# A change to a kernel

A Trainium2 kernel in raw Bass. Each change is traced through the code before it is run; then its result is given, and at the end why.

## The inputs

From the reference program:

~~~python
D_MODEL = 1024
BATCH = 1
SEQ = 512
DEPTH = 2
N_MIXERS = 2
N_RET_LAYERS = (DEPTH + 1) // 2
N_CONV_LAYERS = DEPTH // 2
RET_HEADS = 4
RET_DK = 256
RET_DV = 512
RET_QK = RET_HEADS * RET_DK
RET_V = RET_HEADS * RET_DV
RET_IN = 2 * RET_QK + 2 * RET_V
RET_CHUNK = 128
ROPE_BASE = 10000.0
CONV_WIDTH = 31
MOE_GROUPS = 4
MOE_EXPERTS_PER_GROUP = 8
MOE_EXPERTS = MOE_GROUPS * MOE_EXPERTS_PER_GROUP
MOE_TOPK = 2
MOE_FF = 512
MOE_BLOCK = 128
NORM_EPS = 1e-6
kernel_name = "hybrid_retention_conformer_hmoe"
_drawn_inputs = setup_inputs
def setup_inputs(seed: int = 0) -> dict:
    key = jax.random.key(seed)
    ks = iter(jax.random.split(key, 32))
    D = D_MODEL
    f32 = jnp.float32
    def nrm(shape, scale):
        return jax.random.normal(next(ks), shape, f32) * scale
    x = jax.random.normal(next(ks), (BATCH, SEQ, D), f32)
    offs = jax.random.randint(next(ks), (BATCH, 1), 0, 1024, dtype=jnp.int32)
    positions = (jnp.arange(SEQ, dtype=jnp.int32)[None, :] + offs).astype(jnp.int32)
    return {
        "x": x,
        "positions": positions,
        "norm_mix_g": 1.0 + nrm((DEPTH, D), 0.01),
        "norm_ffn_g": 1.0 + nrm((DEPTH, D), 0.01),
        "ret_w_in": nrm((N_RET_LAYERS, D, RET_IN), D ** -0.5),
        "ret_head_g": 1.0 + nrm((N_RET_LAYERS, RET_V), 0.01),
        "ret_w_out": nrm((N_RET_LAYERS, RET_V, D), RET_V ** -0.5),
        "conv_w_pw1": nrm((N_CONV_LAYERS, D, 2 * D), D ** -0.5),
        "conv_b_pw1": nrm((N_CONV_LAYERS, 2 * D), 0.01),
        "conv_w_dw": nrm((N_CONV_LAYERS, CONV_WIDTH, D), CONV_WIDTH ** -0.5),
        "conv_b_dw": nrm((N_CONV_LAYERS, D), 0.01),
        "conv_ln_g": 1.0 + nrm((N_CONV_LAYERS, D), 0.01),
        "conv_ln_b": nrm((N_CONV_LAYERS, D), 0.01),
        "conv_w_pw2": nrm((N_CONV_LAYERS, D, D), D ** -0.5),
        "conv_b_pw2": nrm((N_CONV_LAYERS, D), 0.01),
        "moe_w_rg": nrm((DEPTH, D, MOE_GROUPS), D ** -0.5),
        "moe_b_rg": nrm((DEPTH, MOE_GROUPS), 0.01),
        "moe_w_re": nrm((DEPTH, D, MOE_EXPERTS), D ** -0.5),
        "moe_b_re": nrm((DEPTH, MOE_EXPERTS), 0.01),
        "moe_w_gate": nrm((DEPTH, MOE_EXPERTS, D, MOE_FF), D ** -0.5),
        "moe_w_up": nrm((DEPTH, MOE_EXPERTS, D, MOE_FF), D ** -0.5),
        "moe_w_down": nrm((DEPTH, MOE_EXPERTS, MOE_FF, D), MOE_FF ** -0.5),
        "final_norm_g": 1.0 + nrm((D,), 0.01),
    }
def setup_inputs(seed=0):
    import zlib
    import numpy as np
    out = dict(_drawn_inputs(seed))
    spreads = {}
    factors = {'ret_head_g': 12.794,
     'conv_b_pw1': 3.908,
     'conv_b_dw': 3.539,
     'conv_ln_g': 33.315,
     'conv_ln_b': 32.31,
     'conv_b_pw2': 21.432,
     'moe_b_rg': 15.118,
     'final_norm_g': 32.057,
     'norm_ffn_g': 5.572,
     'moe_b_re': 4.593}
    for name, (base, spread) in spreads.items():
        noise = np.random.default_rng([zlib.crc32(name.encode()), seed]).standard_normal(out[name].shape)
        drawn = base * np.exp(spread * noise) if base else spread * noise
        out[name] = jnp.asarray(drawn.astype(out[name].dtype))
    for name, factor in factors.items():
        out[name] = (out[name] * factor).astype(out[name].dtype)
    return out
~~~

## The kernel

This version passes the check below. Parts that the changes do not touch are left out, as marked.

~~~python
from contextlib import ExitStack
import numpy as np
import concourse.bass as bass
from concourse import mybir
ALU = mybir.AluOpType
ACT = mybir.ActivationFunctionType
F32 = mybir.dt.float32
F32R = mybir.dt.float32r
I32 = mybir.dt.int32
U32 = mybir.dt.uint32
AX = mybir.AxisListType.X
P = 128
S = 512
D = 1024
NT = S // P
KT = D // P
HEADS, DK, DV = 4, 256, 512
QK, RV = HEADS * DK, HEADS * DV
WIDTH = 31
PAD = WIDTH - 1
NG, NPG = 4, 8
NE = NG * NPG
FF = 512
NL = 2
EPS = 1e-6
BLK = 32
QW = D // 4
GRP = 8
NBLK = 72
BIG = 1.0e6
FAR = 1.0e30
SLOT = 4096
NSLOT = 6
NWT = 4
TILES = 8
C_ID, C_TRI, C_ONE, C_IOTA, C_MOD = 0, 128, 256, 384, 456
C_INV, C_QOFF, C_REV4, C_REV32, C_A = 584, 585, 586, 590, 622
C_EYE, C_HALVES, NCONST = 630, 662, 698
G_MIX, G_FFN, G_HEAD, B_PW1, B_DW, LN_G, LN_B, W_DW = 0, 16, 32, 48, 64, 72, 80, 88
G_ROWS = W_DW + KT * WIDTH
NPAR = G_ROWS + NL * KT
DEPTH = 3
LOOPED = NE // DEPTH * DEPTH
SPARE = 3 * DEPTH
ROUNDS = 2
HELD = (15, 13)
DVE_HOT = 5
DIAGS = 16
TWO_PI = 6.283185307179586
PI = 3.1415925
ROUND = 12582912.0
TURN = (6.28125, 0.0019350051879882812, 3.0199159819567e-07)
class Link:
    def __init__(self, eng, sem):
        self.eng, self.sem, self.n = eng, sem, 0
    def sent(self, ins):
        ins.then_inc(self.sem, 1)
        self.n = self.n + 1
    def wait(self):
        self.eng.wait_ge(self.sem, self.n)
    def done(self, ins):
        self.sent(ins)
        self.wait()
def program(nc, x_in, pos_in, const_in, decay_in, par_in, w_qk, w_v, w_g, w_out, w_pw1, w_pw2, b_pw2,
            w_router, b_router, w_gu0, w_gu1, w_down, g_final, tok_in, out):
    with ExitStack() as ctx:
        def sb(name, shape, dt=F32):
            return ctx.enter_context(nc.sbuf_tensor(name, shape, dt))
        def sem(name):
            return ctx.enter_context(nc.semaphore(name))
        def sems(name, n):
            return [sem(f"{name}{i}") for i in range(n)]
        def next_tensor():
            return -(-nc.sbuf_base // 32) * 32
        ps = ctx.enter_context(nc.psum_tensor("ps", [P, 8, 512], F32))
# ... lines 76 to 88 left out
        trig = sb("trig", [P, 2, S])
# ... lines 90 to 109 left out
        def over(name, shape, under, words):
            return nc.alloc_sbuf_tensor_at(name, shape, F32R, offset=under + 4 * words)
# ... lines 112 to 121 left out
        y_hi = over("y_hi", [P, QW], area_c_at, route_at)
        y_lo = over("y_lo", [P, QW], area_c_at, route_at + QW)
        slot_tok = over("slot_tok", [P, S], area_c_at, route_at + 2 * QW)
        ident = const[:, C_ID:C_ID + P]
        ones = const[:, C_ONE:C_ONE + P]
        eps = small[:, 0:1]
        ss = small[:, 4:8]
        rt = small[:, 8:12]
        rstd = small[:, 12:16]
# ... lines 131 to 134 left out
        xn = area_a[:, :].rearrange("p (i d) -> p i d", i=NT)
# ... lines 136 to 164 left out
        group_hot = room[:, 1768:1784].rearrange("p (i g) -> p i g", i=NT)
        pick, best, second, gate = (room[:, 1784 + 4 * n:1788 + 4 * n] for n in range(4))
        slot_of, first_slot = room[:, 1800:1808], room[:, 1808:1816]
        coef = coef_r[:, :, :].bitcast(F32)
        ranki, blki = room[:, 1816:1824].bitcast(I32), room[:, 1824:1832].bitcast(I32)
        count, blocks, upto = room[:, 1832:1864].bitcast(I32), room[:, 1864:1896], room[:, 1896:1928]
        places = [ring[:, n, :] for n in range(NSLOT)] + \
            [area_c[:, 0:SLOT], area_b[:, 0:SLOT], hT[:, :, :].rearrange("p k s -> p (k s)"), spare[:, :]]
        gfin = bias_2[:, :]
        hot_blocks = bias_2[:, S:S + (8 - DVE_HOT) * NBLK].rearrange("p (j b) -> p j b", b=NBLK)
        tok_number = trig[:, 0, :]
        slot_loaded = sems("slot_loaded", 3 * DEPTH + 1)
        x_loaded = sems("x_loaded", NT)
        const_loaded = sem("const_loaded")
        first_loaded = sem("first_loaded")
        decay_loaded = sem("decay_loaded")
        par_loaded = sem("par_loaded")
        router_loaded = sem("router_loaded")
        pos_loaded = sem("pos_loaded")
        gfin_loaded = sem("gfin_loaded")
        out_stored = sem("out_stored")
        dve_link = sem("dve_link")
        act_link = sem("act_link")
        root_ready = sem("root_ready")
        x_root_ready, x_scale_ready = sem("x_root_ready"), sem("x_scale_ready")
        xn_ready = sem("xn_ready")
        hT_mm = sem("hT_mm")
        hT_even = sem("hT_even")
        hT_odd = sem("hT_odd")
        hi_ready, lo_ready, tile_used = sem("hi_ready"), sem("lo_ready"), sem("tile_used")
        hThi_ready, hTlo_ready, oTlo_ready = sem("hThi_ready"), sem("hTlo_ready"), sem("oTlo_ready")
        combined = sem("combined")
        cum_ready = sem("cum_ready")
        idx_mm = sem("idx_mm")
        rstd_ready = sem("rstd_ready")
        slots_spread = sem("slots_spread")
        slots_hot = sem("slots_hot")
        rank_mm = sem("rank_mm")
        onehot_ready = sem("onehot_ready")
        logit_mm = sem("logit_mm")
        logitT_mm = sem("logitT_mm")
        logitT_ready = sem("logitT_ready")
# ... lines 207 to 209 left out
        rot_ready, sT_ready, on_ready, x_added = (
            sem(n) for n in ("rot_ready", "sT_ready", "on_ready", "x_added"))
# ... lines 212 to 224 left out
        def both(name):
            return sems(name, NL)
# ... lines 227 to 230 left out
        tok_loaded, slot_known, tok_hot, y_split, y_rounded, first_mm, second_mm, added = (
            both(n) for n in ("tok_loaded", "slot_known", "tok_hot", "y_split", "y_rounded", "first_mm", "second_mm", "added"))
# ... lines 233 to 236 left out
        def expert_base(l, s):
            return after_ret[s] + l * (16 * loads_of[s] + in_conv[s])
# ... lines 239 to 243 left out
        def diagonal(c, n):
            return diag[:, c, n, :] if n < DIAGS else diag_more[:, (n - DIAGS) * KT + c, :]
        def tile_column(output, k):
            return (k % 4) * D + (k // 4) * 512 if output else k * 512
        A, B = 0, 4
        block = ctx.enter_context(nc.Block())
        @block.sync
        def _(sp):
            def load_slot(s, w):
                sp.dma_start(places[s], w).then_inc(slot_loaded[s], 16)
# ... lines 254 to 269 left out
            def load_first(s, l):
                w, e = first_in[s]
                load_slot(s, w[l, e])
# ... lines 273 to 282 left out
            def first_experts(l, tiles):
                for s, (w, e) in enumerate(first_in[:6]):
                    if s < 4:
                        sp.wait_ge(lo_ready, tiles[s])
                    elif s == 4:
                        sp.wait_ge(tile_used, NWT + tiles[4])
                    load_slot(s, w[l, e])
# ... lines 290 to 361 left out
            for i in range(NT):
                sp.wait_ge(xn_ready, 4 * 3 + i + 1)
                sp.dma_start(out[i * P:(i + 1) * P, :], xn[:, i, :]).then_inc(out_stored, 16)
            sp.wait_ge(out_stored, 16 * NT)
        @block.gpsimd
        def _(pool):
            def split_lo(n, place, s, at):
                pool.wait_ge(hi_ready, n + 1)
                nc.gpsimd.tensor_tensor(w_lo[:, place, :], ring[:, s, at:at + 512],
                                        w_hi[:, place, :].bitcast(F32), ALU.subtract).then_inc(lo_ready, 1)
            with pool.Fori(0, HEADS) as h:
                for s in range(4):
                    for k in range(TILES):
                        split_lo(4 * TILES * h + (s * TILES + k), k % NWT, s, tile_column(s == 3, k))
            for l in range(NL):
                if l == 1:
                    for n in range(pw1_tiles + 2 * TILES):
                        split_lo(ret_tiles + n, n % NWT, n // TILES % 4, tile_column(False, n % TILES))
                pool.wait_ge(first_known[l], 1)
                for j in range(DVE_HOT, 8):
                    nc.gpsimd.tensor_scalar(hot_blocks[:, j - DVE_HOT, :], const[:, C_IOTA:C_IOTA + NBLK],
                                            first_slot[:, j:j + 1], None, ALU.is_equal).then_inc(pool_hot, 1)
                for j in range(DVE_HOT, 8):
                    pool.wait_ge(pool_hot, l * (8 - DVE_HOT) + (j - DVE_HOT + 1))
                    nc.gpsimd.tensor_tensor(
                        block_hot_r[:, :, j, :],
                        hot_blocks[:, j - DVE_HOT:j - DVE_HOT + 1, :].to_broadcast([P, 3, NBLK]),
                        coef[:, :, j:j + 1].to_broadcast([P, 3, NBLK]), ALU.mult).then_inc(spread_pool[l], 1)
                pool.wait_ge(idx_ready[l], 1)
                pool.wait_ge(tok_loaded[l], 16)
                total = pool.value_load(cum[0:1, NE:NE + 1], min_val=NE, max_val=NBLK - 1)
                with pool.Fori(0, total) as t:
                    pool.wait_ge(tok_hot[l], t + 1)
                    pool.nop(nofuse=True)
                    pool.tensor_copy(slot_now[:, :], slots[:, bass.ds(t, 1)]).then_inc(slot_known[l], 1)
                    pool.wait_ge(slot_known[l], t + 1)
                    pool.wait_ge(second_mm[l], t + 1)
                    pool.nop(nofuse=True)
                    nc.gpsimd.tensor_scalar(slot_tok[:, :], tok_number, slot_now[:, 0:1], None,
                                            ALU.is_equal).then_inc(tok_hot[l], 1)
        @block.scalar
        def _(act):
            link = Link(act, act_link)
            def norm_roots(n, x_ready):
                for i in range(NT):
                    x_ready(i)
                    link.done(nc.scalar.activation(xn[:, i, :], x[:, i, :], ACT.Square, accum_out=ss[:, i:i + 1]))
                    nc.scalar.activation(rt[:, i:i + 1], ss[:, i:i + 1], ACT.Sqrt, bias=eps,
                                         scale=1.0 / D).then_inc(root_ready, 1)
            def split_hi(n, place, s, at):
                act.wait_ge(tile_used, n + 1)
                nc.scalar.copy(w_hi[:, place, :], ring[:, s, at:at + 512]).then_inc(hi_ready, 1)
            def norm_hi(n, m, gain, tiles=range(KT)):
                for k in tiles:
                    act.wait_ge(hT_mm, KT * n + k + 1)
                    nc.scalar.activation(hT_hi[:, k, :], ps[:, k, :], ACT.Copy,
                                         scale=par[:, gain + k:gain + k + 1]).then_inc(hThi_ready, 1)
            def first_half(added, count):
                for i in range(NT):
                    act.wait_ge(added, count + i + 1)
                    link.sent(nc.scalar.activation(area_a[:, i * 512:(i + 1) * 512], x[:, i, 0:512], ACT.Square,
                                                   accum_out=ss_first[:, i:i + 1]))
                link.wait()
                link.done(nc.scalar.activation(ss_bias, ss_first, ACT.Identity, bias=eps, scale=1.0 / D))
            def turned_x(n, added, count):
                def turned(k):
                    act.wait_ge(hT_mm, KT * n + k + 1)
                    nc.scalar.copy(hT[:, k, :], ps[:, k, :]).then_inc(hT_even, 1)
                def second_half(i):
                    act.wait_ge(added, count + i + 1)
                    link.sent(nc.scalar.activation(area_a[:, 2048 + i * 512:2048 + (i + 1) * 512], x[:, i, 512:D],
                                                   ACT.Square, accum_out=ss[:, i:i + 1]))
                def root(i):
                    nc.scalar.activation(rt[:, i:i + 1], ss[:, i:i + 1], ACT.Sqrt, bias=ss_bias[:, i:i + 1],
                                         scale=1.0 / D).then_inc(root_ready, 1)
# ... lines 437 to 449 left out
            def expert_norm(l):
                nc.scalar.activation(small[:, 40:41], small[:, 0:1], ACT.Exp)
                act.wait_ge(rstd_ready, l + 1)
                for i in range(NT):
                    nc.scalar.activation(xn[:, i, :], x[:, i, :], ACT.Copy, scale=rstd[:, i:i + 1]) \
                        .then_inc(xn_ready, 1)
            def expert_blocks(l):
                act.wait_ge(exp_arg[l], 1)
                nc.scalar.activation(group_exp, group_exp, ACT.Exp).then_inc(exp_ready[l], 1)
                act.wait_ge(exp_arg[l], 2)
                nc.scalar.activation(expert_exp, expert_exp, ACT.Exp).then_inc(exp_ready[l], 1)
                act.wait_ge(slots_hot, l + 1)
                nc.scalar.copy(slot_hot_r[:, :, :].rearrange("p j (g s) -> p j g s", g=4),
                               hgT[:, :, :].unsqueeze(2).to_broadcast([P, 8, 4, BLK])).then_inc(slots_spread, 1)
                act.wait_ge(cum_ready, l + 1)
                total = act.value_load(cum[0:1, NE:NE + 1], min_val=NE, max_val=NBLK - 1)
                act.wait_ge(idx_ready[l], 1)
                with act.Fori(0, total) as t:
                    act.wait_ge(gu_mm[l], t + 1)
                    nc.scalar.activation(sg_e[:, :], ps[:, 2, 0:P], ACT.Silu).then_inc(silu_ready[l], 1)
                    act.wait_ge(y_mm[l], t + 1)
                    act.wait_ge(second_mm[l], t + 1)
                    nc.scalar.activation(y_hi[:, :], ps[:, 3, P:P + QW], ACT.Copy,
                                         scale=slots[:, bass.ds(t + NBLK, 1)]).then_inc(y_rounded[l], 1)
# ... lines 474 to 479 left out
                def split(s, first, last):
                    for k in range(first, last):
                        split_hi(4 * TILES * h + (s * TILES + k), k % NWT, s, tile_column(s == 3, k))
# ... lines 483 to 537 left out
            def split_conv(first, last):
                for n in range(first, last):
                    if n % TILES == 0:
                        s = n // TILES % 4
                        act.wait_ge(slot_loaded[s], expert_base(1, s) - in_conv[s] + (16 if n < pw1_tiles else 32))
                    split_hi(ret_tiles + n, n % NWT, n // TILES % 4, tile_column(False, n % TILES))
            split_conv(0, 2)
            nc.scalar.activation(small[:, 40:41], small[:, 0:1], ACT.Sqrt)
            norm_roots(1, lambda i: act.wait_ge(combined, i + 1))
            norm_hi(2, 1, G_MIX + KT, range(0, KT // 2))
            split_conv(2, NWT)
# ... lines 549 to 568 left out
            for c in range(4):
                act.wait_ge(shifted, c + 1)
                nc.scalar.activation(z_squares[:, c, :], z[:, c, :], ACT.Square).then_inc(squared, 1)
            act.wait_ge(conv_mm, 2)
            for c in (4, 5):
                nc.scalar.activation(z[:, c, :], ps[:, c, :], ACT.Identity,
                                     bias=par[:, B_DW + c:B_DW + c + 1]).then_inc(z_ready, 1)
            for c in (4, 5):
                act.wait_ge(z_ready, c + 1)
                nc.scalar.activation(z_squares[:, c, :], z[:, c, :], ACT.Square).then_inc(squared, 1)
            nc.scalar.activation(small[:, 40:41], small[:, 0:1], ACT.Sqrt)
            act.wait_ge(var_ready, 1)
# ... lines 581 to 588 left out
                act.wait_ge(zh_ready, k + 1)
                nc.scalar.copy(hT_hi[:, k, :], z[:, k, :]).then_inc(hThi_ready, 1)
            split_conv(pw1_tiles + NWT, pw1_tiles + 2 * TILES)
            nc.scalar.activation(small[:, 40:41], small[:, 0:1], ACT.Sqrt)
            first_half(x2_added, 0)
            turned_x(3, x2_added, NT)
            expert_norm(1)
            expert_blocks(1)
            nc.scalar.activation(small[:, 40:41], small[:, 0:1], ACT.Sqrt)
            norm_roots(3, lambda i: act.wait_ge(combined, NT + i + 1))
        @block.tensor
        def _(pe):
            def turn_norm(n):
                for i in range(NT):
                    pe.wait_ge(xn_ready, 4 * (n - 1) + i + 1)
                    for k in range(KT):
                        last = nc.tensor.transpose(ps[:, k, i * P:(i + 1) * P], xn[:, i, k * P:(k + 1) * P], ident)
                        if i == NT - 1:
                            last.then_inc(hT_mm, 1)
            def turn_x(added, count):
                for k in range(KT):
                    for i in range(NT):
                        if k == 0:
                            pe.wait_ge(added, count - NT)
                        elif k == KT // 2:
                            pe.wait_ge(added, count - NT + i + 1)
                        last = nc.tensor.transpose(ps[:, k, i * P:(i + 1) * P], x[:, i, k * P:(k + 1) * P], ident)
                    last.then_inc(hT_mm, 1)
            def stay_awake(bank, times):
                for _ in range(times):
                    nc.tensor.matmul(ps[:, bank, :], ident, const[:, 0:512], start=True, stop=True)
            def three(at, lhs, rhs, start, stop):
                nc.tensor.matmul(at, lhs[0], rhs[0], start=start, stop=False)
                nc.tensor.matmul(at, lhs[0], rhs[1], start=False, stop=False)
                return nc.tensor.matmul(at, lhs[1], rhs[0], start=False, stop=stop)
            def product(number, bank, weights_stand, operand=None, begin=True, last=True, tiles=range(TILES),
                        split=None, turned=None, done=None):
                tokens = operand or (hT_hi, hT_lo)
                for k in tiles:
                    w = (w_hi[:, k % NWT, :], w_lo[:, k % NWT, :])
                    pe.wait_ge(lo_ready, number(k) + 1)
                    if split is not None:
                        pe.wait_ge(hThi_ready, split[0] + k + 1)
                        pe.wait_ge(hTlo_ready, split[0] + k + 1)
                    if turned is not None:
                        pe.wait_ge(oT_ready, turned + (k + 1))
                        pe.wait_ge(oTlo_ready, turned + (k + 1))
                    row = k % 4 if operand else k
                    for m in range(4):
                        if split is not None and k == tiles[0] and 0 < m < split[1]:
                            pe.wait_ge(hTlo_ready, split[0] + m + 1)
                        cols = slice(m * P, (m + 1) * P)
                        start, stop = begin and k == tiles[0], last and k == tiles[-1]
                        if weights_stand:
                            ins = three(ps[:, bank + m, :], [t[:, cols] for t in w], [t[:, row, :] for t in tokens],
                                        start, stop)
                        else:
                            ins = three(ps[:, bank + m, :], [t[:, row, cols] for t in tokens], w, start, stop)
                        if done is not None and k == tiles[-1] and m < 3:
                            ins.then_inc(done, 1)
                    ins.then_inc(tile_used, 1)
            def pick_rows(l, t):
                pe.wait_ge(rows_known[l], t + 1)
                if not (isinstance(t, int) and t == 0):
                    pe.wait_ge(staged[l], t)
                for i in range(NT):
                    for g in range(4):
                        last = nc.tensor.matmul(ps[32 * g:32 * g + 32, 0, 0:QW], block_rows[:, i, :],
                                                xn[:, i, g * QW:(g + 1) * QW],
                                                start=(i == 0), stop=(i == NT - 1), tile_position=(0, 32 * g))
                last.then_inc(pick_mm[l], 1)
            def route(l):
                for k in range(KT):
                    pe.wait_ge(hT_odd if k % 2 else hT_even, 4 * l + k // 2 + 1)
                    at = 64 * (k % 2)
                    last = nc.tensor.matmul(ps[at:at + NG + NE, 0, :], wr[:, l, k, :], hT[:, k, :],
                                            start=(k < 2), stop=(k >= KT - 2), tile_position=(0, at))
                last.then_inc(logitT_mm, 1)
                pe.wait_ge(logitT_ready, l + 1)
                for i in range(NT):
                    last = nc.tensor.matmul(ps[:, 1, i * 64:i * 64 + NG + NE], logitsT[:, i * P:(i + 1) * P],
                                            const[0:64 + NG + NE, C_HALVES:C_HALVES + NG + NE], start=True, stop=True)
                last.then_inc(logit_mm, 1)
                stay_awake(4, 6)
                pe.wait_ge(onehot_ready, l + 1)
                nc.tensor.matmul(ps[:, 5, 0:9 * NE], counting[:, 0, :], onehot_r[:, :], start=True, stop=False)
                for j in range(8):
                    last = nc.tensor.matmul(
                        ps[:, 5, (j + 1) * NE:9 * NE].rearrange("p (r e) -> p r e", e=NE), counting[:, 1, :],
                        onehot_r[:, j * NE:(j + 1) * NE].unsqueeze(1).to_broadcast([P, 8 - j, NE]),
                        start=False, stop=(j == 7))
                last.then_inc(rank_mm, 1)
                stay_awake(4, 4)
                for i in range(NT):
                    pe.wait_ge(xn_ready, 4 * (2 * l) + i + 1)
                pick_rows(l, 0)
                pe.wait_ge(cum_ready, l + 1)
                after_first = pe.value_load(cum[0:1, 1:2], min_val=1, max_val=NBLK - 1)
                pe.wait_ge(slots_spread, l + 1)
                for j in range(8):
                    if j < DVE_HOT:
                        pe.wait_ge(spread_ready[l], j + 1)
                    else:
                        pe.wait_ge(spread_pool[l], j + 1 - DVE_HOT)
                    last = nc.tensor.matmul(ps[:, 1, 0:3 * NBLK].rearrange("p (q b) -> p q b", q=3), slot_hot_r[:, j, :],
                                            block_hot_r[:, :, j, :], start=(j == 0), stop=(j == 7))
                last.then_inc(idx_mm, 1)
                return after_first
            def put_rows(half, bank, done):
                for i in range(2):
                    cols = slice((2 * half + i) * P, (2 * half + i + 1) * P)
                    for n, part in enumerate((y_hi, y_lo)):
                        for g in range(4):
                            rows = slice(32 * g, 32 * g + 32)
                            last = nc.tensor.matmul(ps[:, bank + g, i * QW:(i + 1) * QW], slot_tok[rows, cols],
                                                    part[rows, :], start=(i == 0 and n == 0), stop=(i == 1 and n == 1),
                                                    tile_position=(32 * g, 0))
                last.then_inc(done, 1)
            def one_block(l, t, turns, s_gu0, s_gu1, s_down):
                gate_up = [places[s].rearrange("p (k w f) -> p k w f", k=KT // 2, w=2) for s in (s_gu0, s_gu1)]
                down = places[s_down].rearrange("p (k d) -> p k d", k=4)
                pe.wait_ge(hgT_ready[l], t + 1)
                for n, (s, done) in enumerate(((s_gu0, gu_half), (s_gu1, gu_mm))):
                    pe.wait_ge(slot_loaded[s], 16 * turns[n] + (expert_base(l, s) + 16))
                    for k in range(KT // 2):
                        for g in range(4):
                            last = nc.tensor.matmul(ps[32 * g:32 * g + 32, 2, 0:256], hgT[:, n * (KT // 2) + k, :],
                                                    gate_up[n][:, k, :, g * P:(g + 1) * P],
                                                    start=(n == 0 and k == 0), stop=(n == 1 and k == KT // 2 - 1),
                                                    tile_position=(0, 32 * g))
                    last.then_inc(done[l], 1)
                    if n == 0:
                        pe.wait_ge(y_split[l], t + 1)
                        pe.wait_ge(tok_hot[l], t + 1)
                        pe.wait_ge(added[l], 4 * t + 4)
                        put_rows(0, 4, first_mm[l])
                pick_rows(l, t + 1)
                pe.wait_ge(added[l], 4 * t + 6)
                put_rows(1, 4, second_mm[l])
                pe.wait_ge(aT_ready[l], t + 1)
                if s_down == SPARE:
                    pe.wait_ge(slot_loaded[SPARE], 16 * l + 16)
                else:
                    pe.wait_ge(slot_loaded[s_down], 16 * turns[1] + (expert_base(l, s_down) + 16))
                for k in range(4):
                    for g in range(4):
                        last = nc.tensor.matmul(ps[32 * g:32 * g + 32, 3, P:P + QW], aT_e[:, k * BLK:(k + 1) * BLK],
                                                down[:, k, g * 256:(g + 1) * 256],
                                                start=(k == 0), stop=(k == 3), tile_position=(0, 32 * g))
                last.then_inc(y_mm[l], 1)
            def experts(l, after_first):
                with pe.Fori(0, after_first) as t:
                    one_block(l, t, (0, 0), 0, 1, SPARE)
                with pe.Fori(0, LOOPED // DEPTH) as turn:
                    for n in range(1, DEPTH + 1):
                        if n == 1:
                            first = pe.value_load(cum[0:1, bass.ds(DEPTH * turn + 1, 1)], min_val=1, max_val=NBLK - 2)
                        else:
                            first = after
                        after = pe.value_load(cum[0:1, bass.ds(DEPTH * turn + (n + 1), 1)], min_val=1, max_val=NBLK - 1)
                        with pe.Fori(first, after) as t:
                            one_block(l, t, (turn, turn + n // DEPTH), *slots_of[n % DEPTH])
                e = NE - 1
                first = pe.value_load(cum[0:1, e:e + 1], min_val=1, max_val=NBLK - 2)
                after = pe.value_load(cum[0:1, e + 1:e + 2], min_val=1, max_val=NBLK - 1)
                with pe.Fori(first, after) as t:
                    one_block(l, t, (e // DEPTH, e // DEPTH), *slots_of[e % DEPTH])
                total = pe.value_load(cum[0:1, NE:NE + 1], min_val=NE, max_val=NBLK - 1)
                pe.wait_ge(y_split[l], total + 1)
                pe.wait_ge(tok_hot[l], total + 1)
                pe.wait_ge(added[l], 4 * total + 4)
                put_rows(0, 0, first_mm[l])
                stay_awake(4, 2)
                put_rows(1, 4, second_mm[l])
            pe.sem_inc(tile_used, NWT)
            pe.wait_ge(const_loaded, 16)
            for i in range(NT):
                pe.wait_ge(x_loaded[i], 16)
                for k in range(KT):
                    last = nc.tensor.transpose(ps[:, k, i * P:(i + 1) * P], x[:, i, k * P:(k + 1) * P], ident)
                    if i == NT - 1:
                        last.then_inc(hT_mm, 1)
            pe.wait_ge(hTlo_ready, 1)
            stay_awake(0, 3)
            for h in range(HEADS):
                def tile(s):
                    return lambda k: 4 * TILES * h + (s * TILES + k)
                pe.wait_ge(x_added, 8 * h + 4)
                if h == 0:
                    product(tile(0), A, True, split=(0, 4), last=False, tiles=range(TILES - 1))
                    pe.wait_ge(x_added, 8)
                    pe.wait_ge(rstd_spread, NT)
                    nc.tensor.matmul(ps[:, B + 3, :], ones, sg[:, 0, :], start=True, stop=True).then_inc(rows_mm, 1)
                    product(tile(0), A, True, split=(0, 0), begin=False, tiles=range(TILES - 1, TILES))
                    pe.wait_ge(rows_copied, 1)
                else:
                    product(tile(0), A, True)
                pe.wait_ge(x_added, 8 * h + 8)
                product(tile(1), B, False)
                pe.wait_ge(rot_ready, 4 * h + 4)
# ... lines 789 to 817 left out
                last.then_inc(sums_turned, 1)
                product(tile(3), A, False, operand=gated, tiles=range(3, 4), turned=4 * h, begin=False)
                pe.wait_ge(on_ready, 4 * h + 4)
                pe.wait_ge(o_var, h + 1)
                product(tile(3), B, False, operand=gated, tiles=range(4, 8))
            turn_x(x_added, 8 * HEADS + 8)
            experts(0, route(0))
            pe.wait_ge(combined, 2)
            stay_awake(0, 1)
            pe.wait_ge(combined, NT)
            turn_norm(2)
            for j in range(4):
                if j >= 2:
                    pe.wait_ge(u_ready, 2 * j - 2)
                product(lambda k: ret_tiles + j * TILES + k, 4 * (j % 2), True, split=(KT, 4))
            def sum_channels(bank, tiles, first, begin, end):
                for g in range(4):
                    last = nc.tensor.matmul(ps[32 * g:32 * g + 32, bank, :], ones[:, 0:BLK], tiles[:, first + g, :],
                                            start=begin, stop=end, tile_position=(0, 32 * g))
                return last
            def sum_quarters(bank, tiles, channels, begin, end):
                for c in channels:
                    for g in range(4):
                        last = nc.tensor.matmul(ps[32 * g:32 * g + 32, bank, 0:P], ones[:, 0:BLK],
                                                tiles[:, c, g * P:(g + 1) * P], start=begin and c == channels[0],
                                                stop=end and c == channels[-1], tile_position=(0, 32 * g))
                return last
            def spread_quarters(at, part):
                for g in range(4):
                    rows = slice(32 * g, 32 * g + 32)
                    last = nc.tensor.matmul(ps[:, 4 + g, at:at + P], ones[rows, :], part[rows, :], start=True,
                                            stop=True, tile_position=(32 * g, 0))
                return last
            def square(r, c):
                return slice(32 * r, 32 * r + 32), slice(32 * c, 32 * c + 32)
            for m in range(ROUNDS):
                pe.wait_ge(u_ready, (6, 8)[m])
                for n in range(WIDTH - HELD[m]):
                    if m == 1 and n == 5:
                        pe.wait_ge(z_ready, 4)
                        sum_channels(0, z, 0, True, True).then_inc(half_mm, 1)
                    if m == 1 and n == 8:
                        pe.wait_ge(half_ready, 1)
                        nc.tensor.matmul(ps[:, 1, :], ones, sums, start=True, stop=True).then_inc(shift_mm, 1)
                    if n == 0 or n == DIAGS:
                        pe.wait_ge(diag_ready, KT if n == 0 else KT + 4)
                    for c in range(4):
                        for r in range(4):
# ... lines 866 to 888 left out
            pe.wait_ge(zv_ready, 2)
            sum_quarters(0, z, range(4, KT), False, True).then_inc(sums_mm, 1)
            pe.wait_ge(squared, 6)
            pe.wait_ge(squared_v, 2)
            sum_quarters(2, z_squares, range(4, KT), False, True).then_inc(sums_mm, 1)
            pe.wait_ge(mean_known, 1)
            spread_quarters(0, ln_mean).then_inc(mean_mm, 1)
# ... lines 896 to 907 left out
        def _(dve):
            link = Link(dve, dve_link)
            V = nc.vector
            def scale_norm(n, tiles=range(NT)):
                for i in tiles:
                    dve.wait_ge(root_ready, 4 * (n - 1) + i + 1)
                    link.done(V.reciprocal(rstd[:, i:i + 1], rt[:, i:i + 1]))
                    if n < 4:
                        V.tensor_scalar(xn[:, i, :], x[:, i, :], rstd[:, i:i + 1], None, ALU.mult) \
                            .then_inc(xn_ready, 1)
                    else:
                        V.scalar_tensor_tensor(out=xn[:, i, :], in0=x[:, i, :], scalar=rstd[:, i:i + 1],
                                               in1=gfin[:, :], op0=ALU.mult, op1=ALU.mult).then_inc(xn_ready, 1)
            def turned_x(n):
                for k in range(1, KT, 2):
                    dve.wait_ge(hT_mm, KT * n + k + 1)
                    V.tensor_copy(hT[:, k, :], ps[:, k, :]).then_inc(hT_odd, 1)
            def expert_norm(l, n):
                dve.wait_ge(root_ready, 4 * (n - 1) + NT)
                V.reciprocal(rstd[:, :], rt[:, :]).then_inc(rstd_ready, 1)
            def norm_lo(n, m, gain, tiles=range(KT)):
                for k in tiles:
                    dve.wait_ge(hThi_ready, KT * m + k + 1)
                    V.scalar_tensor_tensor(out=hT_lo[:, k, :], in0=ps[:, k, :], scalar=par[:, gain + k:gain + k + 1],
                                           in1=hT_hi[:, k, :].bitcast(F32), op0=ALU.mult, op1=ALU.subtract) \
                        .then_inc(hTlo_ready, 1)
            def first_max(l, scores, best, rev, n, oh, ready=None):
                shape = [P, NT, n]
                link.done(V.tensor_tensor(eq[:, :, 0:n], scores, best.unsqueeze(2).to_broadcast(shape), ALU.is_equal))
                link.done(V.tensor_tensor(eq[:, :, 0:n], eq[:, :, 0:n], rev.unsqueeze(1).to_broadcast(shape), ALU.mult))
                link.done(V.tensor_reduce(pick[:, :], eq[:, :, 0:n], AX, ALU.max))
                ins = V.tensor_tensor(oh, eq[:, :, 0:n], pick[:, :].unsqueeze(2).to_broadcast(shape), ALU.is_equal)
                if ready is None:
                    link.done(ins)
                else:
                    ins.then_inc(ready, 1)
            def know_rows(l, t):
# ... lines 945 to 953 left out
                V.tensor_tensor(block_rows[:, :, :], both_hot[:, 0:NT, :], both_hot[:, NT:2 * NT, :], ALU.add) \
                    .then_inc(rows_known[l], 1)
                V.tensor_scalar(pos[:, :], pos[:, :], -float(BLK), None, ALU.add).then_inc(hot_step[l], 1)
            def stage(l, t):
                if not (isinstance(t, int) and t == 0):
                    dve.wait_ge(hgT_ready[l], t)
                dve.wait_ge(pick_mm[l], t + 1)
                V.transpose(hg[:, :, :].rearrange("p k s -> p (k s)"), ps[:, 0, 0:QW]).then_inc(staged[l], 1)
            def turned_block(l, t):
                dve.wait_ge(staged[l], t + 1)
                V.tensor_tensor(hgT[:, :, :], hg[:, :, :],
                                par[:, G_ROWS + KT * l:G_ROWS + KT * (l + 1)].unsqueeze(2).to_broadcast([P, KT, BLK]),
                                ALU.mult).then_inc(hgT_ready[l], 1)
            def route(l):
# ... lines 968 to 1032 left out
                link.sent(V.tensor_tensor(slot_of, pos[:, :], first_slot, ALU.subtract))
                V.tensor_scalar(pos[:, :], pos[:, :], -float(BLK), None, ALU.add).then_inc(hot_step[l], 1)
                link.wait()
                V.sem_inc(first_known[l], 1)
# ... lines 1037 to 1058 left out
                V.sem_inc(idx_ready[l], 1)
            def add_tile(i, bank):
                return V.tensor_tensor(x[:, i, :].rearrange("p (g c) -> p g c", g=4),
                                       x[:, i, :].rearrange("p (g c) -> p g c", g=4),
                                       ps[:, bank:bank + 4, i % 2 * QW:(i % 2 + 1) * QW], ALU.add)
            def expert_blocks(l, n):
                total = dve.value_load(cum[0:1, NE:NE + 1], min_val=NE, max_val=NBLK - 1)
                with dve.Fori(0, total) as t:
                    know_rows(l, t + 1)
                    dve.wait_ge(first_mm[l], t + 1)
                    add_tile(0, 4).then_inc(added[l], 1)
                    add_tile(1, 4).then_inc(added[l], 1)
                    dve.wait_ge(silu_ready[l], t + 1)
                    V.tensor_tensor(a_e[:, :], sg_e[:, :], ps[:, 2, P:2 * P], ALU.mult).then_inc(act_ready[l], 1)
                    dve.wait_ge(act_ready[l], t + 1)
                    V.transpose(aT_e[:, :], a_e[:, :]).then_inc(aT_ready[l], 1)
                    stage(l, t + 1)
                    turned_block(l, t + 1)
                    dve.wait_ge(second_mm[l], t + 1)
                    add_tile(2, 4).then_inc(added[l], 1)
                    add_tile(3, 4).then_inc(added[l], 1)
                    dve.wait_ge(y_rounded[l], t + 1)
                    V.scalar_tensor_tensor(out=y_lo[:, :], in0=ps[:, 3, P:P + QW],
                                           scalar=slots[:, bass.ds(t + NBLK, 1)], in1=y_hi[:, :].bitcast(F32),
                                           op0=ALU.mult, op1=ALU.subtract).then_inc(y_split[l], 1)
                if l == 1:
                    dve.wait_ge(gfin_loaded, 32)
                for i in range(NT):
                    if i % 2 == 0:
                        dve.wait_ge(second_mm[l] if i else first_mm[l], total + 1)
                    dve.wait_ge(added[l], 4 * total + (i + 1))
                    add_tile(i, 4 if i > 1 else 0).then_inc(combined, 1)
                    if i > 1:
                        scale_norm(n, [i - 2])
                scale_norm(n, [NT - 2, NT - 1])
            V.memset(small[:, 0:4], EPS).then_inc(pad_zero, 1)
            link.done(V.memset(cum[:, 0:1], 0))
            dve.wait_ge(par_loaded, 16)
            norm_lo(0, 0, G_MIX, range(0, KT // 2))
            V.sem_inc(x_added, 4)
            norm_lo(0, 0, G_MIX, range(KT // 2, KT))
            V.sem_inc(x_added, 4)
            dve.wait_ge(const_loaded, 16)
            dve.wait_ge(pos_loaded, 16)
            link.done(V.tensor_copy(ang, area_b[:, 0:S].bitcast(I32)))
            link.done(V.tensor_scalar(ang, ang, const[:, C_INV:C_INV + 1], None, ALU.mult))
# ... lines 1105 to 1132 left out
            with dve.Fori(0, HEADS) as h:
                for n, dst in enumerate((qT, kT)):
# ... lines 1135 to 1144 left out
                    V.tensor_tensor(dst[:, 0, :], tmp[:, 0, :], tmp[:, 1, :], ALU.subtract).then_inc(rot_ready, 1)
                    V.tensor_tensor(dst[:, 1, :], tmp[:, 2, :], tmp[:, 3, :], ALU.add).then_inc(rot_ready, 1)
                for j in range(NT):
                    dve.wait_ge(sc_mm, 4 * h + (j + 1))
# ... lines 1149 to 1154 left out
                def gate_head(f):
                    dve.wait_ge(o_squared, 4 * h + (f + 1))
                    dve.wait_ge(sg_ready, 4 * h + (f + 1))
                    V.scalar_tensor_tensor(out=sg[:, f, :], in0=ps[:, B + f, :],
                                           scalar=par[:, bass.ds(4 * h + (G_HEAD + f), 1)], in1=sg[:, f, :],
                                           op0=ALU.mult, op1=ALU.mult).then_inc(on_ready, 1)
                def gated_lo(f):
                    dve.wait_ge(oT_ready, 4 * h + (f + 1))
                    V.tensor_tensor(oT_lo[:, f, :], sg[:, f, :], oT_hi[:, f, :].bitcast(F32), ALU.subtract) \
                        .then_inc(oTlo_ready, 1)
# ... lines 1165 to 1200 left out
            def glu(j):
                for c in (2 * j, 2 * j + 1):
                    dve.wait_ge(sig_ready, c + 1)
                    V.scalar_tensor_tensor(out=uT[:, c, PAD:PAD + S], in0=ps[:, 4 * (j % 2) + c % 2, :],
                                           scalar=par[:, B_PW1 + c:B_PW1 + c + 1], in1=sig[:, c % 2, :],
                                           op0=ALU.add, op1=ALU.mult).then_inc(u_ready, 1)
# ... lines 1207 to 1255 left out
            def centre(c):
                V.tensor_tensor(z[:, c, :], z[:, c, :], mean, ALU.subtract).then_inc(centred, 1)
            def scale_z(c):
                dve.wait_ge(centred, c + 1)
                V.scalar_tensor_tensor(out=z[:, c, :].rearrange("p (g s) -> p g s", g=4), in0=ps[:, 4:8, P:2 * P],
                                       scalar=1.0 / BLK, in1=z[:, c, :].rearrange("p (g s) -> p g s", g=4),
                                       op0=ALU.mult, op1=ALU.mult).then_inc(zn_ready, 1)
# ... lines 1263 to 1290 left out
_NAMES = ("x_in", "pos_in", "const_in", "decay_in", "par_in", "w_qk", "w_v", "w_g", "w_out", "w_pw1", "w_pw2", "b_pw2",
# ... lines 1292 to 1314 left out
def kernel(**inputs):
# ... lines 1316 to 1319 left out
    def strips(w):
        return w.reshape(NL, 4, KT, BLK).transpose(1, 3, 0, 2).reshape(P, NL * KT)
    def columns(w):
        return w.reshape(-1, P).T
    def crossed(w):
        return w.reshape(2, 4, 4, BLK, -1).transpose(0, 2, 1, 3, 4).reshape(D, -1)
# ... lines 1326 to 1331 left out
    def slots(w):
        n = w.shape[1]
        return w.reshape(KT, P, n, 512).transpose(2, 1, 0, 3).reshape(n, P, SLOT)
    def tiled(w):
        rows, cols = w.shape[2:]
        return w.reshape(NL, NG, NPG, 4, rows // P, BLK, cols).transpose(0, 2, 1, 3, 5, 4, 6).reshape(NL, NE, P, SLOT)
# ... lines 1338 to 1354 left out
    aps = [nc.dram_tensor(n, arrays[n].shape, mybir.dt.from_np(arrays[n].dtype), kind="ExternalInput").ap()
           for n in _NAMES]
    out = nc.dram_tensor("out", (S, D), F32, kind="ExternalOutput").ap()
# ... lines 1358 to 1361 left out
~~~

## The check

Each version is built for the chip and then run in the instruction-level simulator with its race detector on. The run must end, and the outputs must be finite and agree with the reference within bounds. A version can fail by a data race, a semaphore race, a deadlock, NaN or inf, wrong values, a read of memory that it has not written, or a refusal by the build. The simulator fills memory that was never written with NaN and refuses most reads of bytes that still belong to an earlier tile.

## Change 1, to the kernel above

~~~diff
--- before.py
+++ after.py
@@ -46,6 +46,7 @@
 HELD = (15, 13)
 DVE_HOT = 5
 DIAGS = 16
+WARM = 3
 TWO_PI = 6.283185307179586
 PI = 3.1415925
 ROUND = 12582912.0
@@ -171,6 +172,11 @@
         places = [ring[:, n, :] for n in range(NSLOT)] + \
             [area_c[:, 0:SLOT], area_b[:, 0:SLOT], hT[:, :, :].rearrange("p k s -> p (k s)"), spare[:, :]]
         gfin = bias_2[:, :]
+        def last_place(i):
+            return (0 if i in (0, 3) else 4), slice(i // 2 * QW, (i // 2 + 1) * QW)
+        def last_sums(i):
+            bank, half = last_place(i)
+            return ps[:, bank:bank + 4, half]
         hot_blocks = bias_2[:, S:S + (8 - DVE_HOT) * NBLK].rearrange("p (j b) -> p j b", b=NBLK)
         tok_number = trig[:, 0, :]
         slot_loaded = sems("slot_loaded", 3 * DEPTH + 1)
@@ -194,6 +200,7 @@
         hi_ready, lo_ready, tile_used = sem("hi_ready"), sem("lo_ready"), sem("tile_used")
         hThi_ready, hTlo_ready, oTlo_ready = sem("hThi_ready"), sem("hTlo_ready"), sem("oTlo_ready")
         combined = sem("combined")
+        last_mm = sem("last_mm")
         cum_ready = sem("cum_ready")
         idx_mm = sem("idx_mm")
         rstd_ready = sem("rstd_ready")
@@ -405,7 +412,11 @@
             def norm_roots(n, x_ready):
                 for i in range(NT):
                     x_ready(i)
-                    link.done(nc.scalar.activation(xn[:, i, :], x[:, i, :], ACT.Square, accum_out=ss[:, i:i + 1]))
+                    if n == 3 and i > 1:
+                        link.done(nc.scalar.activation(xn[:, i, :].rearrange("p (g c) -> p g c", g=4), last_sums(i),
+                                                       ACT.Square, accum_out=ss[:, i:i + 1]))
+                    else:
+                        link.done(nc.scalar.activation(xn[:, i, :], x[:, i, :], ACT.Square, accum_out=ss[:, i:i + 1]))
                     nc.scalar.activation(rt[:, i:i + 1], ss[:, i:i + 1], ACT.Sqrt, bias=eps,
                                          scale=1.0 / D).then_inc(root_ready, 1)
             def split_hi(n, place, s, at):
@@ -595,13 +606,15 @@
             expert_norm(1)
             expert_blocks(1)
             nc.scalar.activation(small[:, 40:41], small[:, 0:1], ACT.Sqrt)
-            norm_roots(3, lambda i: act.wait_ge(combined, NT + i + 1))
+            norm_roots(3, lambda i: act.wait_ge(combined, NT + i + 1) if i < 2 else act.wait_ge(last_mm, i))
         @block.tensor
         def _(pe):
             def turn_norm(n):
                 for i in range(NT):
                     pe.wait_ge(xn_ready, 4 * (n - 1) + i + 1)
                     for k in range(KT):
+                        if i == 0 and k == KT // 2:
+                            pe.wait_ge(combined, NT)
                         last = nc.tensor.transpose(ps[:, k, i * P:(i + 1) * P], xn[:, i, k * P:(k + 1) * P], ident)
                         if i == NT - 1:
                             last.then_inc(hT_mm, 1)
@@ -704,6 +717,20 @@
                                                     part[rows, :], start=(i == 0 and n == 0), stop=(i == 1 and n == 1),
                                                     tile_position=(32 * g, 0))
                 last.then_inc(done, 1)
+            def put_x(i):
+                bank, half = last_place(i)
+                for g in range(4):
+                    nc.tensor.matmul(ps[:, bank + g, half], ident, x[:, i, g * QW:(g + 1) * QW],
+                                     start=True, stop=False)
+            def put_last(i):
+                bank, half = last_place(i)
+                for n, part in enumerate((y_hi, y_lo)):
+                    for g in range(4):
+                        rows = slice(32 * g, 32 * g + 32)
+                        last = nc.tensor.matmul(ps[:, bank + g, half], slot_tok[rows, i * P:(i + 1) * P], part[rows, :],
+                                                start=(i == 0 and n == 0), stop=(i != 1 and n == 1),
+                                                tile_position=(32 * g, 0))
+                return last
             def one_block(l, t, turns, s_gu0, s_gu1, s_down):
                 gate_up = [places[s].rearrange("p (k w f) -> p k w f", k=KT // 2, w=2) for s in (s_gu0, s_gu1)]
                 down = places[s_down].rearrange("p (k d) -> p k d", k=4)
@@ -754,13 +781,26 @@
                 with pe.Fori(first, after) as t:
                     one_block(l, t, (e // DEPTH, e // DEPTH), *slots_of[e % DEPTH])
                 total = pe.value_load(cum[0:1, NE:NE + 1], min_val=NE, max_val=NBLK - 1)
+                pe.wait_ge(added[l], 4 * total + 4)
+                if l == 1:
+                    put_x(2)
                 pe.wait_ge(y_split[l], total + 1)
                 pe.wait_ge(tok_hot[l], total + 1)
-                pe.wait_ge(added[l], 4 * total + 4)
-                put_rows(0, 0, first_mm[l])
-                stay_awake(4, 2)
-                put_rows(1, 4, second_mm[l])
+                if l == 0:
+                    put_rows(0, 0, first_mm[l])
+                    stay_awake(4, 2)
+                    put_rows(1, 4, second_mm[l])
+                else:
+                    put_last(0).then_inc(last_mm, 1)
+                    put_last(1)
+                    put_last(2).then_inc(last_mm, 1)
+                    pe.wait_ge(combined, NT + 1)
+                    put_x(3)
+                    put_last(3).then_inc(last_mm, 1)
             pe.sem_inc(tile_used, NWT)
+            pe.wait_ge(pad_zero, 2)
+            for _ in range(WARM):
+                nc.tensor.matmul(ps[:, 0, :], trig[:, 0, 0:P], trig[:, 0, :], start=True, stop=True)
             pe.wait_ge(const_loaded, 16)
             for i in range(NT):
                 pe.wait_ge(x_loaded[i], 16)
@@ -773,7 +813,8 @@
             for h in range(HEADS):
                 def tile(s):
                     return lambda k: 4 * TILES * h + (s * TILES + k)
-                pe.wait_ge(x_added, 8 * h + 4)
+                if h > 0:
+                    pe.wait_ge(x_added, 8 * h + 4)
                 if h == 0:
                     product(tile(0), A, True, split=(0, 4), last=False, tiles=range(TILES - 1))
                     pe.wait_ge(x_added, 8)
@@ -824,7 +865,6 @@
             experts(0, route(0))
             pe.wait_ge(combined, 2)
             stay_awake(0, 1)
-            pe.wait_ge(combined, NT)
             turn_norm(2)
             for j in range(4):
                 if j >= 2:
@@ -915,6 +955,11 @@
                     if n < 4:
                         V.tensor_scalar(xn[:, i, :], x[:, i, :], rstd[:, i:i + 1], None, ALU.mult) \
                             .then_inc(xn_ready, 1)
+                    elif i > 1:
+                        V.scalar_tensor_tensor(out=xn[:, i, :].rearrange("p (g c) -> p g c", g=4), in0=last_sums(i),
+                                               scalar=rstd[:, i:i + 1],
+                                               in1=gfin[:, :].rearrange("p (g c) -> p g c", g=4),
+                                               op0=ALU.mult, op1=ALU.mult).then_inc(xn_ready, 1)
                     else:
                         V.scalar_tensor_tensor(out=xn[:, i, :], in0=x[:, i, :], scalar=rstd[:, i:i + 1],
                                                in1=gfin[:, :], op0=ALU.mult, op1=ALU.mult).then_inc(xn_ready, 1)
@@ -1083,15 +1128,24 @@
                                            op0=ALU.mult, op1=ALU.subtract).then_inc(y_split[l], 1)
                 if l == 1:
                     dve.wait_ge(gfin_loaded, 32)
-                for i in range(NT):
-                    if i % 2 == 0:
-                        dve.wait_ge(second_mm[l] if i else first_mm[l], total + 1)
-                    dve.wait_ge(added[l], 4 * total + (i + 1))
-                    add_tile(i, 4 if i > 1 else 0).then_inc(combined, 1)
-                    if i > 1:
-                        scale_norm(n, [i - 2])
-                scale_norm(n, [NT - 2, NT - 1])
+                if l == 0:
+                    for i in range(NT):
+                        if i % 2 == 0:
+                            dve.wait_ge(second_mm[l] if i else first_mm[l], total + 1)
+                        dve.wait_ge(added[l], 4 * total + (i + 1))
+                        add_tile(i, 4 if i > 1 else 0).then_inc(combined, 1)
+                        if i > 1:
+                            scale_norm(n, [i - 2])
+                    scale_norm(n, [NT - 2, NT - 1])
+                else:
+                    dve.wait_ge(added[l], 4 * total + 2)
+                    for i in range(2):
+                        dve.wait_ge(last_mm, i + 1)
+                        tile = x[:, i, :].rearrange("p (g c) -> p g c", g=4)
+                        V.tensor_tensor(tile, tile, last_sums(i), ALU.add).then_inc(combined, 1)
+                    scale_norm(n)
             V.memset(small[:, 0:4], EPS).then_inc(pad_zero, 1)
+            V.memset(trig[:, 0, :], 0.0).then_inc(pad_zero, 1)
             link.done(V.memset(cum[:, 0:1], 0))
             dve.wait_ge(par_loaded, 16)
             norm_lo(0, 0, G_MIX, range(0, KT // 2))
~~~

### Trace

1. The diff, in order.
 - `WARM = 3`.
 - `last_place` and `last_sums`: tiles 0 and 3 use banks 0-3, tiles 1 and 2 use banks 4-7; column half is `i // 2`.
 - New semaphore `last_mm`.
 - `norm_roots`: for n == 3, tiles 2 and 3 square PSUM instead of `x`, waiting on `last_mm`.
 - `turn_norm`: `combined` >= NT moves to i == 0, k == 4.
 - New `put_x`, `put_last`; the tail of `experts` splits by layer.
 - PE start: wait `pad_zero` 2, three matmuls on `trig` into bank 0.
 - `x_added` wait dropped for h == 0; `combined` NT dropped before `turn_norm(2)`.
 - `scale_norm`: tiles 2, 3 read PSUM at n = 4. DVE tail splits by layer. `trig` memset is added.

2. Places. Tile 0: banks 0-3, columns 0:256. Tile 1: banks 4-7, columns 0:256. Tile 2: banks 4-7, columns 256:512. Tile 3: banks 0-3, columns 256:512. `last_sums(i)` is [P, 4, 256], equal to a row of `x` or `gfin` rearranged with g=4.

3. Written bits in banks 4-7. `put_x(2)` has `start=True`, so over all 128 partitions it clears each bank, then sets bits on 256:512. `put_last(1)` has start False: its first part finds 0:256 clear and overwrites, and `y_lo` adds. `put_last(2)` adds both parts onto x. Does anything clear these bits in between? `put_last(0)` starts in banks 0-3 only. Sums for tiles 1 and 2 are right.

4. Banks 0-3. `put_last(0)` starts each of the four banks once at n == 0, since g picks the bank. Later `put_x(3)` clears the bits of those banks but leaves the data of tile 0. It follows `combined` >= NT+1, posted by the DVE add that reads tile 0, so the PE write does not meet that read either. `put_last(3)` adds onto x. The stop flag for tile 1 is absent, but the stop of tile 2 in the same bank precedes any read, much as `put_rows` stops only on its second half.

5. Is x final when `put_x` reads it? With four initial counts implied by the first-trip wait `4 * t + 4` at t = 0, trip t ends at 4t+8; the last, t = total-1, ends at 4*total+4. PE waits for exactly that before `put_x(2)`, so the DVE adds to tiles 2 and 3 and their reads of banks 4-7 have completed. The DVE itself waits 4*total+2, which is tile 1's add of the last trip. No later write to x[:, 2] or x[:, 3] exists in this branch.

6. Does `put_x(2)`, issued before the `y_split` wait, disturb y? ACT and DVE then read bank 3, while the write is in banks 4-7. `put_last(0)`, which writes bank 3, comes after `y_split` total+1, and that increment follows `y_rounded`. Closed.

7. Row tiles. In `put_last`, row tile 32g always writes bank+g, so two different row tiles never share a bank. The `put_x` matmuls use the full array; the same mix occurs where `stay_awake(4, 2)` precedes `put_rows(1, 4, ...)`. The Trainium skill says matmuls complete in program order and singles out different row tiles of one mode for the collision. No two such writes occur here.

8. ACT against DVE on PSUM. DVE reads tile 1 (banks 4-7) after `last_mm` 2. Could ACT read tile 2 in the same banks meanwhile? ACT must first pass i = 1, waiting `combined` NT+2, which is the completion of that DVE read. Then DVE's scaled read of tile 2 waits `root_ready` 15, after ACT's square. ACT's tile 3 read, at `last_mm` 3, lies in banks 0-3 while DVE reads 4-7. DVE's tile 3 read follows root 16. PE's writes to banks 0-3 run beside reads of 4-7 only. No shared bank at one time.

9. `last_mm` counts: 1 after tile 0, 2 after tile 2 (tile 1 is earlier on PE), 3 after tile 3. ACT waits 2 and 3; DVE waits 1 and 2. All increments are PE's. Removed final `first_mm[1]` and `second_mm[1]`: in-loop waits need at most `total` of each, by Pool for t = total-1 and by ACT and DVE likewise. Nothing printed needs total+1 for layer 1. Cycle check: PE waits `combined` NT+1, needing `last_mm` 1, already posted.

10. `xn` squares on ACT: do they overwrite rows that `pick_rows` still reads? The final pick precedes `put_last(0)` on PE, and ACT starts after `combined` NT+1. Closed. DVE overwrites xn tile by tile after the root.

11. `turn_norm(2)`. PE has waited `combined` 2, so the DVE reads of banks 0-3 (tiles 0, 1) are complete. For i = 0, k = 0..3 write banks 0-3 while DVE may read banks 4-7 for tile 3. At k = 4 `combined` 4 comes before bank 4. `xn_ready` 5 and `combined` 4 are both reached by the DVE without PE. Sound.

12. h == 0 without `x_added` 4. What protects banks 0-3 from `norm_lo`? At k = 0 the product waits `hTlo_ready` 1 for m = 0, then `hTlo_ready` m+1 for m = 1, 2, 3. The increment for k = m is DVE's completed read of bank m, itself after ACT's `hThi_ready` m+1. Each bank is released before its write. Banks 4-7 still wait `x_added` 8, but what releases them is `hTlo_ready`, waited in `product(tile(0))`, and `rstd_spread`, since `x_added` is posted here by a bare `sem_inc`.

13. Warm-up. `trig` is F32 [P, 2, 512]; the memset writes plane 0 before the read, with `pad_zero` reaching 2. Is a later write of `trig` ordered after the PE reads? DVE continues through `norm_lo`, which waits `hThi_ready`, which follows `hT_mm`, which PE posts after the three matmuls. Lines 1105-1132 come after that. Bank 0 is next written by PE's own transposes. The zeros keep the product finite.

14. Other users of `pad_zero` are not printed. The two shown increments are DVE's first two instructions, so a wait for 1 still means `eps` is written. A hidden wait for a later count, or a hidden increment elsewhere, cannot be judged.

15. Operands. `put_x` uses `ident` against `x`, the pair `turn_x` already transposes; output 256 fp32 columns in one bank. Each new DVE instruction takes one PSUM tensor input, the other being SBUF. ACT reading four banks with a strided pattern has the shape of `add_tile`'s operand. Values: x plus y is formed in fp32 PSUM, and an identity product reproduces x if x is plain fp32; its declaration is hidden, but DVE reads it without a bitcast while the F32R tiles `y_hi` and `hT_hi` are bitcast.

16. Weighing. No fault follows from the printed lines. The riskiest new access is ACT's read of tile 2 in banks 4-7 beside DVE's of tile 1, closed by `x_ready(1)` waiting `combined` NT+2. The leftover risk is hidden uses of `pad_zero` and the dtype of `x`. The forecast is a pass.

Verdict before the run: it passes the check (chance of passing: 82 in 100).

### Result

The version passed the check. It also gave the right result on a Trainium2 chip.

## Why change 1 passed

A near version failed with a data race:

~~~text
PsumBankConflict: PSUM bank conflict (core 0): DVE READ(ps) and the earlier Activation READ(ps) both use PSUM bank 4, partitions 0-31, and nothing orders them: the earlier instruction is Activation instruction #569 and engine DVE is only synchronized with Activation instructions through #568.
Prior Instruction I-1572 : ACT Activation wait:S[last_mm]>=1 out=[dt.float32@area_a_set+3072:[[4096, 128], [1, 1024]], dt.float32@small_set+7:[[64, 128], [1, 1]]] in=[dt.float32@ps_set+2304:[[4096, 128], [512, 4], [1, 256]], 0, 1, 0] func=ActivationFunctionType.Square  update:S[act_link]++1
[cut]
~~~

From that version to this one (the hunks that bear on the fault; 2 others are left out):

~~~diff
--- before.py
+++ after.py
@@ -173,6 +173,9 @@
             [area_c[:, 0:SLOT], area_b[:, 0:SLOT], hT[:, :, :].rearrange("p k s -> p (k s)"), spare[:, :]]
         gfin = bias_2[:, :]
+        def last_place(i):
+            return (0 if i in (0, 3) else 4), slice(i // 2 * QW, (i // 2 + 1) * QW)
         def last_sums(i):
-            return ps[:, 4:8, i % 2 * QW:(i % 2 + 1) * QW]
+            bank, half = last_place(i)
+            return ps[:, bank:bank + 4, half]
         hot_blocks = bias_2[:, S:S + (8 - DVE_HOT) * NBLK].rearrange("p (j b) -> p j b", b=NBLK)
         tok_number = trig[:, 0, :]
@@ -604,5 +607,5 @@
             expert_blocks(1)
             nc.scalar.activation(small[:, 40:41], small[:, 0:1], ACT.Sqrt)
-            norm_roots(3, lambda i: act.wait_ge(combined, NT + i + 1) if i < 2 else act.wait_ge(last_mm, 1))
+            norm_roots(3, lambda i: act.wait_ge(combined, NT + i + 1) if i < 2 else act.wait_ge(last_mm, i))
         @block.tensor
         def _(pe):
@@ -705,9 +708,5 @@
                 last.then_inc(idx_mm, 1)
                 return after_first
-            def put_x(i, groups):
-                for g in groups:
-                    nc.tensor.matmul(ps[:, 4 + g, i % 2 * QW:(i % 2 + 1) * QW], ident, x[:, i, g * QW:(g + 1) * QW],
-                                     start=(i == 2), stop=False)
-            def put_rows(half, bank, done, fresh=True):
+            def put_rows(half, bank, done):
                 for i in range(2):
                     cols = slice((2 * half + i) * P, (2 * half + i + 1) * P)
@@ -716,8 +715,21 @@
                             rows = slice(32 * g, 32 * g + 32)
                             last = nc.tensor.matmul(ps[:, bank + g, i * QW:(i + 1) * QW], slot_tok[rows, cols],
-                                                    part[rows, :], start=(fresh and i == 0 and n == 0),
-                                                    stop=(i == 1 and n == 1),
+                                                    part[rows, :], start=(i == 0 and n == 0), stop=(i == 1 and n == 1),
                                                     tile_position=(32 * g, 0))
                 last.then_inc(done, 1)
+            def put_x(i):
+                bank, half = last_place(i)
+                for g in range(4):
+                    nc.tensor.matmul(ps[:, bank + g, half], ident, x[:, i, g * QW:(g + 1) * QW],
+                                     start=True, stop=False)
+            def put_last(i):
+                bank, half = last_place(i)
+                for n, part in enumerate((y_hi, y_lo)):
+                    for g in range(4):
+                        rows = slice(32 * g, 32 * g + 32)
+                        last = nc.tensor.matmul(ps[:, bank + g, half], slot_tok[rows, i * P:(i + 1) * P], part[rows, :],
+                                                start=(i == 0 and n == 0), stop=(i != 1 and n == 1),
+                                                tile_position=(32 * g, 0))
+                return last
             def one_block(l, t, turns, s_gu0, s_gu1, s_down):
                 gate_up = [places[s].rearrange("p (k w f) -> p k w f", k=KT // 2, w=2) for s in (s_gu0, s_gu1)]
~~~

The easiest place to break is the final norm, where ACT squares one tile's sums in PSUM while DVE scales another's. After tile 2's root, `root_ready` reaches 15. DVE may then run the `scalar_tensor_tensor` on `last_sums(2)` while ACT squares tile 3, and nothing orders the two.

`return (0 if i in (0, 3) else 4)` keeps this right: tile 2 is in banks 4-7 and tile 3 in banks 0-3. The reuse of banks 0-3 is held by `pe.wait_ge(combined, NT + 1)`, which is DVE's finished add of tile 0. ACT's read of tile 2 against DVE's add of tile 1, both in banks 4-7, is ordered by the wait for `combined` at NT + 2.

The near version put both tiles in `ps[:, 4:8, ...]`. Its message names ACT #569 reading `ps_set+2304`, which is 4 * 512 + 256 (bank 4, column 256), with output `area_a_set+3072` and `small_set+7`: tile 3's square. DVE was synchronized only through #568, likely tile 2's root, so the DVE read is likely tile 2's scale.

The message supplies the rule for this pair. The Trainium skill's PSUM page agrees: a ScalarE read and a VectorE read of one bank and quadrant collide, even in disjoint columns. The changed version also gave the right result on a chip. The near version on a chip: not run.

The trace in hindsight. Step 8 decided it: "ACT's tile 3 read, at `last_mm` 3, lies in banks 0-3 while DVE reads 4-7". That is the pair in the near version's message. Step 16 instead ranked tile 2 against tile 1 as riskiest, a pair that `combined` orders.

Step 11 is false in "both reached by the DVE without PE": both counts follow `add_tile(2, 4)`, which waits for PE's `second_mm[0]` at total + 1. PE posts that earlier, inside `experts`, so no cycle arises. Step 15 is false in "Each new DVE instruction takes one PSUM tensor input": the new `V.memset(trig[:, 0, :], 0.0)` takes none.

Steps 13, 14 and 15 rested on left-out lines (later `trig` writes, other uses of `pad_zero`, the dtype of `x`). The pass settles these for this program.

To carry over. When a change makes ScalarE and VectorE read sums straight from PSUM, list for each pair of tiles whether the reads are ordered, and check that unordered ones lie in different banks, not merely in different columns.
